# A change to a kernel

A Trainium2 kernel in raw Bass. Each change is traced through the code before it is run; then its result is given, and at the end why.

## The inputs

From the reference program:

~~~python
D_MODEL = 2048
BATCH = 1
SEQ = 256
DEPTH = 2
N_DIFF_HEADS = 8
DIFF_HEAD_DIM = 64
DIFF_V_DIM = 2 * DIFF_HEAD_DIM
ATTN_WIDTH = N_DIFF_HEADS * DIFF_V_DIM
CONV_WIDTH = D_MODEL - ATTN_WIDTH
CONV_K = 3
IN_PROJ_WIDTH = 3 * ATTN_WIDTH + 3 * CONV_WIDTH
D_FF = -(-8 * D_MODEL // (3 * 256)) * 256
ROPE_THETA = 10000.0
EPS = 1e-6
Q_BLOCK = 128
kernel_name = 'hybrid_diffattn_shortconv_encoder'
_drawn_inputs = setup_inputs
def setup_inputs(seed: int = 0) -> dict:
    key = jax.random.key(seed)
    ks = jax.random.split(key, 15)
    f32 = jnp.float32
    nrm = lambda k, shape, s: jax.random.normal(k, shape, f32) * s
    return {
        'x': nrm(ks[0], (BATCH, SEQ, D_MODEL), 1.0),
        'norm_mix': 1.0 + nrm(ks[1], (DEPTH, D_MODEL), 0.02),
        'w_in': nrm(ks[2], (DEPTH, D_MODEL, IN_PROJ_WIDTH), D_MODEL ** -0.5),
        'lambda_q1': nrm(ks[3], (DEPTH, DIFF_HEAD_DIM), 0.1),
        'lambda_k1': nrm(ks[4], (DEPTH, DIFF_HEAD_DIM), 0.1),
        'lambda_q2': nrm(ks[5], (DEPTH, DIFF_HEAD_DIM), 0.1),
        'lambda_k2': nrm(ks[6], (DEPTH, DIFF_HEAD_DIM), 0.1),
        'subln': 1.0 + nrm(ks[7], (DEPTH, DIFF_V_DIM), 0.02),
        'conv_w': nrm(ks[8], (DEPTH, CONV_K, CONV_WIDTH), CONV_K ** -0.5),
        'w_out': nrm(ks[9], (DEPTH, D_MODEL, D_MODEL), D_MODEL ** -0.5),
        'norm_ffn': 1.0 + nrm(ks[10], (DEPTH, D_MODEL), 0.02),
        'w_gate': nrm(ks[11], (DEPTH, D_MODEL, D_FF), D_MODEL ** -0.5),
        'w_up': nrm(ks[12], (DEPTH, D_MODEL, D_FF), D_MODEL ** -0.5),
        'w_down': nrm(ks[13], (DEPTH, D_FF, D_MODEL), D_FF ** -0.5),
        'norm_final': 1.0 + nrm(ks[14], (D_MODEL,), 0.02),
    }
def setup_inputs(seed=0):
    import zlib
    import numpy as np
    out = dict(_drawn_inputs(seed))
    spreads = {}
    factors = {'subln': 4.078, 'norm_ffn': 3.237, 'norm_final': 2.782}
    for name, (base, spread) in spreads.items():
        noise = np.random.default_rng([zlib.crc32(name.encode()), seed]).standard_normal(out[name].shape)
        drawn = base * np.exp(spread * noise) if base else spread * noise
        out[name] = __import__('jax').numpy.asarray(drawn.astype(out[name].dtype))
    for name, factor in factors.items():
        out[name] = (out[name] * factor).astype(out[name].dtype)
    return out
~~~

## The kernel

This version passes the check below. Parts that the changes do not touch are left out, as marked.

~~~python
import math
import numpy as np
from concourse import mybir
import concourse.bass as bass
F32 = mybir.dt.float32
F32R = mybir.dt.float32r
BF16 = mybir.dt.bfloat16
ALU = mybir.AluOpType
ACT = mybir.ActivationFunctionType
AX_X = mybir.AxisListType.X
P = 128
S = 256
QT = S // P
DM = 2048
DEPTH = 2
HEADS = 8
HD = 64
AW = HEADS * 2 * HD
CW = DM - AW
FF = -(-8 * DM // (3 * 256)) * 256
EPS = 1e-6
THETA = 10000.0
KT = DM // P
FT = FF // P
CT = CW // P
COLS = 512
BT = COLS // P
NCH = DM // COLS
UNIT_KT = 2
LOAD_KT = 2 * UNIT_KT
NRAW = 4
NSPLIT = 4
FINAL_UNITS = NSPLIT - 1
UNITS = KT // UNIT_KT
DUNITS = FT // UNIT_KT
FIRST_UNITS = 4
NQK = 2 * AW // COLS
NV = AW // COLS
# ... lines 39 to 44 stand in the diff
C_CONV = C_FFN + DEPTH * KT
C_SUB = C_CONV + DEPTH * 3 * CT
N_CONST = C_SUB + DEPTH
class Block:
    def __init__(self, plan, layer, name, i, by_tokens, units):
# ... lines 50 to 86 stand in the diff
    start = -(-nc.sbuf_base // 32) * 32
    end = nc.sbuf_top
    place = [start]
    def at(name, shape, dtype, offset):
        return nc.alloc_sbuf_tensor_at(name, shape, dtype, offset=offset)
# ... lines 92 to 97 left out
    raw = put("raw", [P, NRAW, LOAD_KT, COLS], F32)
    whi = put("whi", [P, NSPLIT, UNIT_KT, COLS], F32R)
    wlo = put("wlo", [P, NSPLIT, UNIT_KT, COLS], F32R)
    resid = put("resid", [P, QT, DM], F32)
    xg_at = place[0]
    xg = put("xg", [P, KT, 2 * S], F32R)
    shared = place[0]
    hidden = put("hidden", [P, FT, 2 * S], F32R)
    shared_end = place[0]
    ev = put("ev", [P, BT, S], F32)
# ... lines 108 to 152 left out
    lambdas = at("lambdas", [P, DEPTH, 2, 2, HD], F32, lam_at)
    lam_prod = at("lam_prod", [P, DEPTH * 2, HD], F32, lam_at + 4 * DEPTH * 4 * HD)
    lam_sum = at("lam_sum", [P, DEPTH * 2], F32, lam_at + 4 * DEPTH * 6 * HD)
# ... lines 156 to 167 stand in the diff
    first_half_landed = [sem(f"first_half_landed{k}") for k in range(FIRST_UNITS)]
    x_t_landed = [sem(f"x_t_landed{k}") for k in range(UNITS)]
# ... lines 170 to 175 left out
    gain_landed = sem("gain_landed")
    stored = sem("stored")
    stored_2 = sem("stored_2")
    tile_done = sem("tile_done")
    unit_taken = sem("unit_taken")
# ... lines 181 to 186 left out
    hi_ready = sem("hi_ready")
# ... lines 188 to 193 left out
    hidden_turned = sem("hidden_turned")
# ... lines 195 to 197 left out
    probs_done = sem("probs_done")
    wt_copied = sem("wt_copied")
# ... lines 200 to 205 stand in the diff
    set_up = sem("set_up")
    warm_set = sem("warm_set")
# ... lines 208 to 220 left out
    w_step = sem("w_step")
# ... lines 222 to 227 stand in the diff
    stage_step = sem("stage_step")
# ... lines 229 to 232 left out
    lo_bits = lambda ap: ap.bitcast(F32)
    def over_tiles(ap):
# ... lines 235 to 240 stand in the diff
        return (C_FFN if norm % 2 else C_MIX) + norm // 2 * KT + tile
    with nc.Block() as block:
        @block.sync
        def _(sp):
            x_v = x.rearrange("o (q p) n -> p (o q) n", p=P)
            def load_x_t(k):
                tiles = slice(UNIT_KT * k, UNIT_KT * (k + 1))
                sp.dma_start(x_t[:, tiles, :], x_t_d[:, tiles, :]).then_inc(x_t_landed[k], 16)
            def load_by_tile(k):
                slot, half = k // 2, k % 2
# ... lines 251 to 267 stand in the diff
                load_by_tile(k)
# ... lines 269 to 273 left out
            sp.dma_start(ident[:], ident_d).then_inc(ident_landed, 16)
            for q in range(QT):
                sp.dma_start(resid[:, q, :], x_v[:, q, :]).then_inc(x_landed[q], 16)
# ... lines 277 to 284 stand in the diff
            sp.wait_ge(stored, 16 * QT)
        @block.gpsimd
        def _(pool):
# ... lines 288 to 290 left out
            def swap(layer, c):
                blk = at_block[layer, "qk", c]
                pool.wait_ge(bank_free, blk.tile0 + BT)
# ... lines 294 to 341 left out
            for q in range(QT):
                pool.wait_ge(ms_ready, 2 * DEPTH + q + 1)
                pool.tensor_tensor(rms_tok[:, q:q + 1], mean_sq[:, q:q + 1], neg_half[:, q:q + 1], ALU.pow
# ... lines 345 to 363 stand in the diff
                for j in range(BT):
                    act.wait_ge(tile_done, blk.tile0 + j + 1)
                    act.activation(ev[:, j, :], bank[blk.bank(j)][:, S:2 * S], ACT.Copy).then_inc(low_copied, 1)
            def squares(norm, c):
                for q in range(QT):
                    if norm == 0:
                        act.wait_ge(x_landed[q], 16)
                    else:
                        act.wait_ge(bank_free, chunk_source(norm, c).tile0 + q + 1)
                    before = norm * QT * NCH + QT * c + q
                    if before > 0:
                        act.wait_ge(squared, before)
                    act.activation(unused_squares[:], resid[:, q, cols_of(c)], ACT.Square,
                                   accum_out=sq_sum[:, q, c:c + 1]).then_inc(squared, 1)
# ... lines 378 to 382 left out
            def split_by_tile(k):
                slot, half = k // 2, k % 2
# ... lines 385 to 388 left out
            def normed(norm, c):
                for i in range(BT):
                    t = BT * c + i
                    g = gain_column(norm, t)
                    act.wait_ge(x_turned, (norm - 1) * KT + t + 1)
                    act.activation(xg[:, t, 0:S], XT[i][:, 0:S], ACT.Copy, scale=consts[:, g:g + 1]).then_inc(xg_hi, 1)
# ... lines 395 to 411 left out
                        act.wait_ge(bank_free, at_block[layer, "gu", g - 1].tile0 + q + 1)
# ... lines 413 to 415 left out
            def hidden_out(layer, g):
                for i in range(2):
                    t = 2 * g + i
                    act.wait_ge(hidden_turned, layer * FT + t + 1)
                    act.activation(hidden[:, t, 0:S], XT[t % BT][:, 0:S], ACT.Copy).then_inc(hidden_hi, 1)
# ... lines 421 to 431 left out
            def head_squares(layer, h):
                act.wait_ge(heads_mixed, layer * HEADS + (h + 1))
                for q in range(QT):
                    last = act.activation(o_tok[:, q, :], MIX[:, P * q:P * (q + 1)], ACT.Square,
# ... lines 436 to 448 left out
            for layer in range(DEPTH):
                mix, ffn = 2 * layer, 2 * layer + 1
                blk = at_block[layer, "qk", 0]
                if layer == 0:
# ... lines 453 to 456 left out
                    for k in range(FIRST_UNITS, UNITS):
                        first_normed(k)
# ... lines 459 to 468 stand in the diff
                act.dma_start(cos_r[:], tables_d[0]).then_inc(tables_landed, 16)
# ... lines 470 to 537 left out
                blk = at_block[layer, "gu", 0]
                split(blk, 0, 2)
                squares(ffn, NCH - 1)
# ... lines 541 to 565 stand in the diff
                act.wait_ge(gained, QT * (NCH - 1) + q + 1)
                act.activation(resid[:, q, DM // 2:DM], resid[:, q, DM // 2:DM], ACT.Copy, scale=rms_tok[:, q:q + 1]
                               ).then_inc(out_ready_2, 1)
                act.wait_ge(out_ready_2, q + 1)
                act.dma_start(out[0, P * q:P * (q + 1), DM // 2:DM], resid[:, q, DM // 2:DM]).then_inc(stored_2, 16)
            act.wait_ge(stored_2, 16 * QT)
        @block.vector
        def _(dve):
# ... lines 574 to 582 stand in the diff
                    dve.wait_ge(low_copied, blk.low0 + j + 1)
                    dve.tensor_tensor(dst, bank[blk.bank(j)][:, 0:S], ev[:, j, :], ALU.add).then_inc(bank_free, 1)
            def rotate(layer, c):
                n = layer * NQK + c
                tiles = qk[:, c * BT:(c + 1) * BT, :]
# ... lines 588 to 590 left out
                dve.tensor_tensor(other[:], other[:], over_tiles(sin_r[:]), ALU.mult).then_inc(rope_step, 1)
# ... lines 592 to 598 stand in the diff
                    dve.tensor_tensor(at_c, bank[blk.bank(q)][:], at_c, ALU.add).then_inc(bank_free, 1)
            def first_low_parts(k):
                for t in range(UNIT_KT * k, UNIT_KT * (k + 1)):
                    g = gain_column(0, t)
                    dve.wait_ge(xg_hi, t + 1)
                    dve.scalar_tensor_tensor(xg[:, t, S:2 * S], x_t[:, t, :], consts[:, g:g + 1],
                                             lo_bits(xg[:, t, 0:S]), ALU.mult, ALU.subtract).then_inc(xg_ready, 1)
            def split_by_tile(k):
                slot, half = k // 2, k % 2
# ... lines 608 to 610 left out
                dve.wait_ge(hi_ready, k + 1)
                dve.tensor_tensor(wlo[:, k, 1], raw[:, slot, UNIT_KT * half + 1, :], lo_bits(whi[:, k, 1]),
                                  ALU.subtract).then_inc(weights_ready, 1)
            def low_parts(norm, c):
                for i in range(BT):
                    t = BT * c + i
                    g = gain_column(norm, t)
                    dve.wait_ge(xg_hi, norm * KT + t + 1)
                    dve.scalar_tensor_tensor(xg[:, t, S:2 * S], XT[i][:, 0:S], consts[:, g:g + 1],
                                             lo_bits(xg[:, t, 0:S]), ALU.mult, ALU.subtract).then_inc(xg_ready, 1)
# ... lines 621 to 707 left out
            def hidden_products(layer, g):
                blk = at_block[layer, "gu", g]
                if layer + g > 0:
                    dve.wait_ge(hidden_turned, layer * FT + 2 * g)
                for q in range(QT):
                    dve.wait_ge(silu_done, (layer * NGU + g) * QT + q + 1)
                    dve.scalar_tensor_tensor(ev[:, QT + q, :], bank[blk.bank(q)][:, S:2 * S], rms_tok[:, q:q + 1],
                                             ev[:, q, :], ALU.mult, ALU.mult).then_inc(bank_free, 1)
            def hidden_low(layer, g):
                for i in range(2):
                    t = 2 * g + i
                    dve.wait_ge(hidden_hi, layer * FT + t + 1)
                    dve.tensor_tensor(hidden[:, t, S:2 * S], XT[t % BT][:, 0:S], lo_bits(hidden[:, t, 0:S]),
                                      ALU.subtract).then_inc(hidden_ready, 1)
# ... lines 722 to 741 left out
            def final_gains(c):
                dve.wait_ge(gain_landed, 16)
                for q in range(QT):
                    at_c = resid[:, q, cols_of(c)]
                    dve.wait_ge(squared, 2 * DEPTH * QT * NCH + QT * c + q + 1)
                    dve.tensor_tensor(at_c, at_c, final_gain[:, cols_of(c)], ALU.mult).then_inc(gained, 1)
# ... lines 748 to 750 left out
            for layer in range(DEPTH):
                mix, ffn = 2 * layer, 2 * layer + 1
                blk = at_block[layer, "qk", 0]
                if layer == 0:
# ... lines 755 to 758 left out
                    for k in range(FIRST_UNITS, UNITS):
# ... lines 760 to 769 stand in the diff
                    norm_spread(layer)
# ... lines 771 to 863 left out
                add_residual(at_block[layer, "out", NCH - 1])
                split(blk, 2, 4)
                low_parts(ffn, NCH - 1)
# ... lines 867 to 890 stand in the diff
                dve.wait_ge(tile_done, blk.tile0 + q + 1)
                dve.tensor_tensor(resid[:, q, at_c], bank[blk.bank(q)][:], resid[:, q, at_c], ALU.add
                                  ).then_inc(bank_free, 1)
                dve.wait_ge(squared, 2 * DEPTH * QT * NCH + QT * (NCH - 1) + q + 1)
                dve.reduce_sum(mean_sq[:, q:q + 1], sq_sum[:, q, :], AX_X).then_inc(ms_step, 1)
                dve.wait_ge(ms_step, 2 * DEPTH + q + 1)
# ... lines 897 to 900 left out
                dve.wait_ge(rms_ready, 2 * DEPTH + q + 1)
                dve.tensor_scalar(resid[:, q, 0:DM // 2], resid[:, q, 0:DM // 2], rms_tok[:, q:q + 1], None, ALU.mult
                                  ).then_inc(out_ready, 1)
# ... lines 904 to 910 stand in the diff
            def products(blk, ks, moving, halves=range(UNIT_KT)):
                if halves[-1] == UNIT_KT - 1:
                    for k in ks:
                        unit_there(blk, k)
                for pair in range(0, BT, 2):
# ... lines 916 to 920 left out
                    for k in ks:
                        for i in halves:
                            kt = UNIT_KT * k + i
                            final = k == blk.units - 1 and i == UNIT_KT - 1
# ... lines 925 to 927 left out
                            for j in js:
                                done = pe.matmul(b[j][:, 0:S], wlo[:, blk.slot(k), i, w[j]], moving[:, kt, 0:S],
                                                 start=False, stop=final, skip_group_check=True)
                                if final:
                                    done.then_inc(tile_done, 1)
                        if pair == BT - 2 and k < blk.units - 1 and halves[-1] == UNIT_KT - 1:
                            done.then_inc(unit_taken, 1)
            def products_by_tokens(blk, ks, standing, order=range(FT)):
                for k in ks:
# ... lines 937 to 943 stand in the diff
                            n = UNIT_KT * k + i
                            kt = order[n]
                            x_hi = standing[:, kt, P * q:P * (q + 1)]
# ... lines 947 to 959 stand in the diff
            def turn_x(norm, c):
                pe.wait_ge(bank_free, chunk_source(norm, c).tile0 + QT)
                for i in range(BT):
                    t = BT * c + i
                    if c > 0:
                        pe.wait_ge(xg_ready, norm * KT + t - BT + 1)
                    for q in range(QT):
                        done = pe.transpose(XT[i][:, P * q:P * (q + 1)], resid[:, q, P * t:P * (t + 1)], ident[:])
                    done.then_inc(x_turned, 1)
# ... lines 969 to 1013 left out
            def turn_hidden(layer, g):
                pe.wait_ge(bank_free, at_block[layer, "gu", g].tile0 + QT)
                if g > 1:
                    pe.wait_ge(hidden_ready, layer * FT + 2 * (g - 1))
                for i in range(2):
                    for q in range(QT):
                        done = pe.transpose(XT[(2 * g + i) % BT][:, P * q:P * (q + 1)],
                                            ev[:, QT + q, P * i:P * (i + 1)], ident[:])
                    done.then_inc(hidden_turned, 1)
            def normed_there(norm, k):
                pe.wait_ge(xg_ready, norm * KT + UNIT_KT * (k + 1))
            pe.wait_ge(warm_set, 1)
            keep_busy(13)
            for layer in range(DEPTH):
                mix_norm, ffn = 2 * layer, 2 * layer + 1
                blk = at_block[layer, "qk", 0]
                if layer == 0:
# ... lines 1031 to 1035 left out
                    for k in range(FIRST_UNITS, UNITS - 2):
                        normed_there(0, k)
                        products(blk, [k], xg)
                    normed_there(0, UNITS - 1)
# ... lines 1040 to 1047 stand in the diff
                    normed_there(mix_norm, UNITS - 1)
                    products(blk, [UNITS - 2, UNITS - 1], xg)
# ... lines 1050 to 1119 left out
                for g in range(1, NGU):
                    blk = at_block[layer, "gu", g]
                    for k in range(UNITS):
# ... lines 1123 to 1143 stand in the diff
    from concourse.bass_utils import run_bass_kernel_spmd
    arr = np.ascontiguousarray
# ... lines 1146 to 1161 left out
    half = HD // 2
# ... lines 1163 to 1176 left out
~~~

## The check

Each version is built for the chip and then run in the instruction-level simulator with its race detector on. The run must end, and the outputs must be finite and agree with the reference within bounds. A version can fail by a data race, a semaphore race, a deadlock, NaN or inf, wrong values, a read of memory that it has not written, or a refusal by the build. The simulator fills memory that was never written with NaN and refuses most reads of bytes that still belong to an earlier tile.

## Change 1, to the kernel above

~~~diff
--- before.py
+++ after.py
@@ -39,6 +39,16 @@
 NG = CW // COLS
 NGU = 2 * FF // COLS
 NORMS = 2 * DEPTH + 1
+SEVEN_QUADS = 8
+FORM_BATCH = 2
+PLAIN_TAIL = (DUNITS - 2, DUNITS - 1)
+TURNS = [
+    [(None, (8,)), (None, (9,)), (None, (10,)), (0, (11,)), (None, (12,)), (1, (13,)), (None, (14,)), (2, (15,)),
+     (None, (16,)), (3, (17,)), (None, (18,)), (4, (19,)), (None, (6,)), (5, (7,)), (None, PLAIN_TAIL)],
+    [(None, (8,)), (None, (9,))] + [(k, (10 + k,)) for k in range(SEVEN_QUADS)]
+    + [(None, (18,)), (None, (19,)), (None, PLAIN_TAIL)],
+]
+LAST_TURNS = TURNS[1][:-2] + [(None, (19,) + PLAIN_TAIL)]
 OUT_ORDER = [0, 1, 2, 3, 4, 5, 8, 9, 10, 11, 6, 7, 12, 13, 14, 15]
 C_MIX = 0
 C_FFN = C_MIX + DEPTH * KT
@@ -50,37 +60,87 @@
         self.layer, self.name, self.i = layer, name, i
         self.by_tokens, self.units = by_tokens, units
         self.tiles = QT if by_tokens else BT
-        self.unit0, self.tile0, self.low0 = plan.units, plan.tiles, plan.lows
-        plan.units += units
+        self.tile0, self.low0 = plan.tiles, plan.lows
         plan.tiles += self.tiles
         plan.lows += 0 if by_tokens else BT
-        self.taken0 = plan.taken
-        plan.taken += units - 1
+        self.load, self.split = {}, {}
+        self.first_unit = None
     def slot(self, k):
-        return (self.unit0 + k) % NSPLIT
+        return self.split[k] % NSPLIT
     def raw(self, k):
-        return (self.unit0 + k) // 2 % NRAW, (self.unit0 + k) % 2
+        return self.load[k] // 2 % NRAW, self.load[k] % 2
     def landed(self, k):
-        return 16 * ((self.unit0 + k) // 2 // NRAW + 1)
+        return 16 * (self.load[k] // 2 // NRAW + 1)
     def bank(self, j):
         return (self.tile0 + j) % BT
+class Quad:
+    def __init__(self, pair, k):
+        self.pair, self.k = pair, k
+        self.split = []
+    def slot(self, n):
+        return self.split[n] % NSPLIT
+    def raw(self):
+        return self.load // 2 % NRAW
+    def landed(self):
+        return 16 * (self.load // 2 // NRAW + 1)
+class Pair:
+    def __init__(self, plan, number, blocks, turns):
+        self.number, self.blocks, self.turns = number, blocks, turns
+        self.quads = {}
+        for quad, ks in turns:
+            if quad is not None:
+                q = self.quads[quad] = Quad(self, quad)
+                q.number = plan.quads
+                plan.quads += 1
+                q.load = plan.loads
+                plan.loads += 2
+                q.split += [plan.split_unit(q.load), plan.split_unit(q.load)]
+            for b in blocks:
+                for k in ks:
+                    plan.unit(b, k)
+            if quad is not None:
+                q.split += [plan.split_unit(q.load), plan.split_unit(q.load)]
+        self.sums_taken = plan.taken[max(q.split[-1] for q in self.quads.values())][1]
 class Plan:
     def __init__(self):
-        self.units = self.tiles = self.lows = self.taken = 0
+        self.loads = self.tiles = self.lows = self.units_taken = self.quads = 0
+        self.taken = []
+        self.last_split = {}
         self.blocks = []
         self.by = {}
+        self.pairs = {}
         for layer in range(DEPTH):
             for name, n, by_tokens, units in (("qk", NQK, False, UNITS), ("v", NV, True, UNITS),
                                               ("gate", 3 * NG, False, UNITS), ("out", NCH, True, UNITS),
                                               ("gu", NGU, True, UNITS), ("down", NCH, True, DUNITS)):
+                made = []
                 for i in range(n):
                     b = Block(self, layer, name, i, by_tokens, units)
                     self.by[layer, name, i] = b
-                    self.blocks.append(b)
-    def owner(self, unit):
-        for b in self.blocks:
-            if unit < b.unit0 + b.units:
-                return b, unit - b.unit0
+                    made.append(b)
+                    if name != "down":
+                        self.blocks.append(b)
+                        for k in range(units):
+                            self.unit(b, k)
+                    elif i % 2:
+                        turns = LAST_TURNS if layer == DEPTH - 1 and i == NCH - 1 else TURNS[i // 2]
+                        pair = Pair(self, layer * NCH // 2 + i // 2, made[-2:], turns)
+                        self.pairs[layer, i // 2] = pair
+                        self.blocks.append(pair)
+    def split_unit(self, load, block=None, last=False):
+        if last:
+            self.taken.append(("tile", block.tile0 + block.tiles))
+        else:
+            self.units_taken += 1
+            self.taken.append(("unit", self.units_taken))
+        self.last_split[load // 2] = len(self.taken) - 1
+        return len(self.taken) - 1
+    def unit(self, block, k):
+        if block.first_unit is None:
+            block.first_unit = k
+        block.load[k] = self.loads
+        self.loads += 1
+        block.split[k] = self.split_unit(block.load[k], block, k == block.units - 1)
 def build_program(nc, x, x_t_d, w_in, w_out, w_gu, w_down, consts_d, lambdas_d, tables_d, ident_d, gain_d, out):
     plan = Plan()
     at_block = plan.by
@@ -156,12 +216,17 @@
     lam_exp = at("lam_exp", [P, DEPTH * 2], F32, lam_at + 4 * DEPTH * 6 * HD + 32)
     lam_dif = at("lam_dif", [P, DEPTH], F32, lam_at + 4 * DEPTH * 6 * HD + 64)
     x_t = at("x_t", [P, KT, S], F32, gates_at)
+    form_hi = at("form_hi", [P, SEVEN_QUADS, 4, P], F32R, xg_at)
+    form_lo = at("form_lo", [P, SEVEN_QUADS, 4, P], F32R, xg_at + 4 * SEVEN_QUADS * 4 * P)
+    form_sum = at("form_sum", [P, SEVEN_QUADS, 4, P], F32, xg_at + 4 * SEVEN_QUADS * 4 * P)
     final_gain = at("final_gain", [P, DM], F32, xg_at)
     bank = [nc.alloc_psum_tensor(f"bank{i}", [P, COLS], F32) for i in range(8)]
     SCORE = [bank[4], bank[5]]
     TURN = bank[6]
     MIX = bank[7]
     XT = [bank[4 + i] for i in range(BT)]
+    SUM_A, SUM_AH, SUM_BHA, SUM_BH = bank[4], bank[5], bank[6], bank[7]
+    F_E, F_S3, F_S2, F_S4 = range(4)
     RMS = bank[6]
     sem = nc.alloc_semaphore
     raw_landed = [[sem(f"raw_landed{i}_{half}") for half in range(2)] for i in range(NRAW)]
@@ -200,6 +265,8 @@
     o_squared = sem("o_squared")
     o_hi = sem("o_hi")
     out_ready_2 = sem("out_ready_2")
+    form_his = sem("form_his")
+    sum_copied = sem("sum_copied")
     weights_ready = sem("weights_ready")
     first_half_ready = sem("first_half_ready")
     bank_free = sem("bank_free")
@@ -222,6 +289,10 @@
     o_scaled = sem("o_scaled")
     o_ready = sem("o_ready")
     hidden_ready = sem("hidden_ready")
+    weight_sums = sem("weight_sums")
+    form_step = sem("form_step")
+    forms_ready = sem("forms_ready")
+    fold_step = sem("fold_step")
     gained = sem("gained")
     out_ready = sem("out_ready")
     rms_ready = sem("rms_ready")
@@ -235,6 +306,9 @@
         return ap.unsqueeze(1).to_broadcast([P, BT, S])
     def cols_of(c):
         return slice(COLS * c, COLS * (c + 1))
+    FORM_STEPS, FOLD_STEPS = 4, 6
+    def batch_number(layer, b):
+        return layer * (SEVEN_QUADS // FORM_BATCH) + b
     def chunk_source(norm, c):
         return at_block[(norm - 1) // 2, "out" if norm % 2 else "down", c]
     def gain_column(norm, tile):
@@ -251,17 +325,33 @@
                 for i, landed in ((0, first_half_landed[k]), (1, raw_landed[slot][half])):
                     sp.dma_start(raw[:, slot, UNIT_KT * half + i, :], w_in[0, 0, :, UNIT_KT * k + i, :]
                                  ).then_inc(landed, 16)
+            def place_free(number):
+                if number >= NRAW:
+                    sp.wait_ge(weights_ready, plan.last_split[number - NRAW] + 1)
             def load(blk, k):
-                number, half = (blk.unit0 + k) // 2, k % 2
+                number, half = blk.load[k] // 2, blk.load[k] % 2
                 slot = number % NRAW
-                if number >= NRAW and half == 0:
-                    sp.wait_ge(weights_ready, 2 * (number - NRAW) + 2)
+                if half == 0:
+                    place_free(number)
                 src, first = {"qk": (w_in, 0), "v": (w_in, NQK), "gate": (w_in, NQK + NV), "out": (w_out, 0),
                               "gu": (w_gu, 0), "down": (w_down, 0)}[blk.name]
                 t = UNIT_KT * k
                 t = OUT_ORDER[t] if blk.name == "out" else t
                 sp.dma_start(raw[:, slot, UNIT_KT * half:UNIT_KT * (half + 1), :],
                              src[blk.layer, first + blk.i, :, t:t + UNIT_KT, :]).then_inc(raw_landed[slot][half], 16)
+            def load_quad(quad):
+                place_free(quad.load // 2)
+                for half, blk in enumerate(quad.pair.blocks):
+                    sp.dma_start(raw[:, quad.raw(), UNIT_KT * half:UNIT_KT * (half + 1), :],
+                                 w_down[blk.layer, blk.i, :, UNIT_KT * quad.k:UNIT_KT * (quad.k + 1), :]
+                                 ).then_inc(raw_landed[quad.raw()][half], 16)
+            def load_pair(pair):
+                for quad, ks in pair.turns:
+                    if quad is not None:
+                        load_quad(pair.quads[quad])
+                    for blk in pair.blocks:
+                        for k in ks:
+                            load(blk, k)
             first, second = plan.blocks[:2]
             for k in range(FIRST_UNITS):
                 load_x_t(k)
@@ -277,8 +367,11 @@
             for k in range(UNITS // 2, UNITS):
                 load(second, k)
             for blk in plan.blocks[2:]:
-                for k in range(blk.units):
-                    load(blk, k)
+                if isinstance(blk, Pair):
+                    load_pair(blk)
+                else:
+                    for k in range(blk.units):
+                        load(blk, k)
             for q in range(QT):
                 sp.wait_ge(out_ready, q + 1)
                 sp.dma_start(out[0, P * q:P * (q + 1), 0:DM // 2], resid[:, q, 0:DM // 2]).then_inc(stored, 16)
@@ -345,19 +438,50 @@
                                    ).then_inc(rms_ready, 1)
         @block.scalar
         def _(act):
+            def split_free(n):
+                if n >= NSPLIT:
+                    kind, count = plan.taken[n - NSPLIT]
+                    act.wait_ge(tile_done if kind == "tile" else unit_taken, count)
             def split(blk, first, last):
                 for k in range(first, last):
-                    unit = blk.unit0 + k
                     slot, half = blk.raw(k)
                     act.wait_ge(raw_landed[slot][half], blk.landed(k))
-                    if unit >= NSPLIT:
-                        prior, i = plan.owner(unit - NSPLIT)
-                        if i == prior.units - 1:
-                            act.wait_ge(tile_done, prior.tile0 + prior.tiles)
-                        else:
-                            act.wait_ge(unit_taken, prior.taken0 + i + 1)
+                    split_free(blk.split[k])
                     act.activation(whi[:, blk.slot(k)], raw[:, slot, half * UNIT_KT:(half + 1) * UNIT_KT, :],
                                    ACT.Copy).then_inc(hi_ready, 1)
+            def split_first(quad):
+                r = quad.raw()
+                act.wait_ge(raw_landed[r][0], quad.landed())
+                split_free(quad.split[0])
+                act.activation(whi[:, quad.slot(0)], raw[:, r, 0:2, :], ACT.Copy).then_inc(hi_ready, 1)
+                act.wait_ge(raw_landed[r][1], quad.landed())
+                split_free(quad.split[1])
+                act.activation(whi[:, quad.slot(1), 0], raw[:, r, 2, :], ACT.Copy).then_inc(hi_ready, 1)
+            def split_second(quad):
+                r = quad.raw()
+                act.wait_ge(weight_sums, 3 * quad.number + 2)
+                split_free(quad.split[2])
+                act.activation(whi[:, quad.slot(2)], raw[:, r, 2:4, :], ACT.Copy).then_inc(hi_ready, 1)
+                act.wait_ge(weight_sums, 3 * quad.number + 3)
+                split_free(quad.split[3])
+                act.activation(whi[:, quad.slot(3)], raw[:, r, 0:2, :], ACT.Copy).then_inc(hi_ready, 1)
+            def turn(pair, n):
+                quad, ks = pair.turns[n]
+                if quad is not None:
+                    split_first(pair.quads[quad])
+                for blk in pair.blocks:
+                    for k in ks:
+                        split(blk, k, k + 1)
+                if quad is not None:
+                    split_second(pair.quads[quad])
+            def form_high(layer, b):
+                quads = slice(FORM_BATCH * b, FORM_BATCH * (b + 1))
+                act.wait_ge(form_step, FORM_STEPS * (batch_number(layer, b) + 1))
+                act.activation(form_hi[:, quads], form_sum[:, quads], ACT.Copy).then_inc(form_his, 1)
+            def sum_out(pair):
+                act.wait_ge(unit_taken, pair.sums_taken)
+                act.wait_ge(form_step, FORM_STEPS * batch_number(pair.number // 2, 3 + pair.number % 2))
+                act.activation(ev[:, 0:2, :].rearrange("p h s -> p (h s)"), SUM_A[:], ACT.Copy).then_inc(sum_copied, 1)
             def low_halves(blk, ev_free=None):
                 if ev_free is not None:
                     act.wait_ge(ev_free[0], ev_free[1])
@@ -459,10 +583,15 @@
                         split(blk, k, k + 1)
                     act.dma_start(lambdas[:], lambdas_d).then_inc(lam_landed, 16)
                 else:
-                    split(blk, 0, 2)
-                    squares(mix, NCH - 1)
-                    split(blk, 2, 4)
-                    normed(mix, NCH - 1)
+                    split(blk, 0, 1)
+                    normed(mix, 1)
+                    split(blk, 1, 2)
+                    squares(mix, 2)
+                    squares(mix, 3)
+                    split(blk, 2, 3)
+                    normed(mix, 2)
+                    split(blk, 3, 4)
+                    normed(mix, 3)
                     split(blk, 4, UNITS)
                 if layer > 0:
                     act.wait_ge(tile_done, at_block[layer, "qk", 0].tile0)
@@ -541,25 +670,46 @@
                 split(blk, 2, 4)
                 normed(ffn, NCH - 1)
                 split(blk, 4, UNITS)
-                for g in range(1, NGU + 1):
-                    blk = at_block[layer, "gu", g] if g < NGU else at_block[layer, "down", 0]
+                for g in range(1, NGU):
+                    blk = at_block[layer, "gu", g]
                     split(blk, 0, 2)
                     silu(layer, g - 1)
                     split(blk, 2, 4)
                     hidden_out(layer, g - 1)
-                    split(blk, 4, 5)
-                    split(blk, 5, blk.units)
-                for d in range(1, NCH):
-                    blk = at_block[layer, "down", d]
-                    split(blk, 0, 2)
-                    if layer == DEPTH - 1 and d == 1:
-                        act.wait_ge(tile_done, at_block[layer, "down", 0].tile0)
-                        act.dma_start(final_gain[:], gain_d).then_inc(gain_landed, 16)
-                    squares(ffn + 1, d - 1)
-                    split(blk, 2, 4)
-                    if layer < DEPTH - 1:
-                        normed(ffn + 1, d - 1)
-                    split(blk, 4, blk.units)
+                    split(blk, 4, UNITS)
+                pair = plan.pairs[layer, 0]
+                turn(pair, 0)
+                silu(layer, NGU - 1)
+                turn(pair, 1)
+                hidden_out(layer, NGU - 1)
+                turn(pair, 2)
+                form_high(layer, 0)
+                for n in range(3, 7):
+                    turn(pair, n)
+                form_high(layer, 1)
+                for n in range(7, 11):
+                    turn(pair, n)
+                form_high(layer, 2)
+                for n in range(11, 15):
+                    turn(pair, n)
+                sum_out(pair)
+                pair = plan.pairs[layer, 1]
+                turn(pair, 0)
+                squares(ffn + 1, 0)
+                squares(ffn + 1, 1)
+                turn(pair, 1)
+                form_high(layer, 3)
+                for n in range(2, 11):
+                    turn(pair, n)
+                sum_out(pair)
+                if layer < DEPTH - 1:
+                    turn(pair, 11)
+                    turn(pair, 12)
+                    normed(ffn + 1, 0)
+                else:
+                    act.dma_start(final_gain[:], gain_d).then_inc(gain_landed, 16)
+                    turn(pair, 11)
+                    squares(ffn + 1, 2)
             squares(2 * DEPTH, NCH - 1)
             for q in range(QT):
                 act.wait_ge(rms_ready, 2 * DEPTH + q + 1)
@@ -574,9 +724,76 @@
             def split(blk, first, last):
                 for k in range(first, last):
                     slot, half = blk.raw(k)
-                    dve.wait_ge(hi_ready, blk.unit0 + k + 1)
+                    dve.wait_ge(hi_ready, blk.split[k] + 1)
                     dve.tensor_tensor(wlo[:, blk.slot(k)], raw[:, slot, half * UNIT_KT:(half + 1) * UNIT_KT, :],
                                       lo_bits(whi[:, blk.slot(k)]), ALU.subtract).then_inc(weights_ready, 1)
+            def split_quad(quad, n, tiles):
+                into = slice(0, tiles.stop - tiles.start)
+                dve.wait_ge(hi_ready, quad.split[n] + 1)
+                dve.tensor_tensor(wlo[:, quad.slot(n), into], raw[:, quad.raw(), tiles, :],
+                                  lo_bits(whi[:, quad.slot(n), into]), ALU.subtract).then_inc(weights_ready, 1)
+            def turn(pair, n):
+                number, ks = pair.turns[n]
+                units = [(blk, k) for blk in pair.blocks for k in ks]
+                if number is None:
+                    for blk, k in units:
+                        split(blk, k, k + 1)
+                    return
+                quad = pair.quads[number]
+                o, a, b, h = (raw[:, quad.raw(), i, :] for i in range(4))
+                step = 3 * quad.number
+                split_quad(quad, 0, slice(0, 2))
+                split_quad(quad, 1, slice(2, 3))
+                dve.wait_ge(weights_ready, quad.split[0] + 1)
+                dve.tensor_tensor(raw[:, quad.raw(), 1:4:2, :], raw[:, quad.raw(), 1:3, :],
+                                  h.unsqueeze(1).to_broadcast([P, 2, COLS]), ALU.add).then_inc(weight_sums, 1)
+                split(units[0][0], units[0][1], units[0][1] + 1)
+                dve.wait_ge(weight_sums, step + 1)
+                dve.tensor_tensor(b, b, a, ALU.add).then_inc(weight_sums, 1)
+                split(units[1][0], units[1][1], units[1][1] + 1)
+                dve.wait_ge(weight_sums, step + 2)
+                dve.tensor_tensor(o, o, b, ALU.add).then_inc(weight_sums, 1)
+                split_quad(quad, 2, slice(2, 4))
+                split_quad(quad, 3, slice(0, 2))
+            def form_sums(layer, b):
+                n = FORM_STEPS * batch_number(layer, b)
+                quads = slice(FORM_BATCH * b, FORM_BATCH * (b + 1))
+                tiles = slice(UNIT_KT * FORM_BATCH * b, UNIT_KT * FORM_BATCH * (b + 1))
+                sums = form_sum[:, quads]
+                if b == 0:
+                    dve.wait_ge(hidden_turned, (layer + 1) * FT)
+                    dve.wait_ge(tile_done, at_block[layer, "down", 0].tile0)
+                dve.tensor_tensor(ev[:], lo_bits(hidden[:, tiles, 0:S]), lo_bits(hidden[:, tiles, S:2 * S]), ALU.add
+                                  ).then_inc(form_step, 1)
+                tok = ev[:].rearrange("p (k u) (h s) -> p k (u h) s", u=UNIT_KT, h=QT)
+                dve.wait_ge(form_step, n + 1)
+                dve.tensor_tensor(sums[:, :, F_E:F_S3 + 1], tok[:, :, 1:3], tok[:, :, 3:4].to_broadcast([P, FORM_BATCH, 2, P]),
+                                  ALU.subtract).then_inc(form_step, 1)
+                dve.wait_ge(form_step, n + 2)
+                dve.tensor_tensor(sums[:, :, F_S2], sums[:, :, F_E], tok[:, :, 2], ALU.add).then_inc(form_step, 1)
+                dve.wait_ge(form_step, n + 3)
+                dve.tensor_tensor(sums[:, :, F_S4], tok[:, :, 0], sums[:, :, F_S2], ALU.subtract).then_inc(form_step, 1)
+            def form_low(layer, b):
+                quads = slice(FORM_BATCH * b, FORM_BATCH * (b + 1))
+                dve.wait_ge(form_his, batch_number(layer, b) + 1)
+                dve.tensor_tensor(form_lo[:, quads], form_sum[:, quads], lo_bits(form_hi[:, quads]), ALU.subtract
+                                  ).then_inc(forms_ready, 1)
+            def fold(pair):
+                left, right = (cols_of(b.i) for b in pair.blocks)
+                n = FOLD_STEPS * pair.number
+                two = ev[:].rearrange("p (i h) s -> p i (h s)", i=2)
+                dve.wait_ge(unit_taken, pair.sums_taken)
+                dve.tensor_tensor(resid[:, 0, left], SUM_A[:], resid[:, 0, left], ALU.add).then_inc(fold_step, 1)
+                dve.wait_ge(sum_copied, pair.number + 1)
+                dve.tensor_tensor(two[:, 0], two[:, 0], SUM_BHA[:], ALU.subtract).then_inc(fold_step, 1)
+                dve.wait_ge(fold_step, n + 2)
+                dve.tensor_tensor(two[:, 1], SUM_BH[:], two[:, 0], ALU.add).then_inc(fold_step, 1)
+                dve.wait_ge(fold_step, n + 3)
+                dve.tensor_tensor(resid[:, 1, left], resid[:, 1, left], two[:, 1], ALU.add).then_inc(fold_step, 1)
+                dve.tensor_tensor(two, SUM_AH[:].unsqueeze(1).to_broadcast([P, 2, COLS]), two, ALU.add
+                                  ).then_inc(fold_step, 1)
+                dve.wait_ge(fold_step, n + 5)
+                dve.tensor_tensor(resid[:, :, right], resid[:, :, right], two, ALU.subtract).then_inc(fold_step, 1)
             def sums(blk, qk_block=None):
                 for j in range(BT):
                     dst = ev[:, j, :] if qk_block is None else qk[:, qk_block * BT + j, :]
@@ -592,7 +809,9 @@
                 dve.tensor_tensor(tiles, tiles, over_tiles(cos_r[:]), ALU.mult).then_inc(rope_step, 1)
                 dve.wait_ge(rope_step, n * 2 + 2)
                 dve.tensor_tensor(tiles, tiles, other[:], ALU.add).then_inc(rope_done, 1)
-            def add_residual(blk):
+            def add_residual(blk, pair=None):
+                if pair is not None:
+                    dve.wait_ge(fold_step, FOLD_STEPS * (pair.number + 1))
                 for q in range(QT):
                     at_c = resid[:, q, cols_of(blk.i)]
                     dve.wait_ge(tile_done, blk.tile0 + q + 1)
@@ -760,10 +979,14 @@
                         first_low_parts(k)
                         split(blk, k, k + 1)
                 else:
-                    split(blk, 0, 2)
-                    add_residual(at_block[layer - 1, "down", NCH - 1])
-                    split(blk, 2, 4)
-                    low_parts(mix, NCH - 1)
+                    split(blk, 0, 1)
+                    low_parts(mix, 1)
+                    split(blk, 1, 2)
+                    add_residual(at_block[layer - 1, "down", 3])
+                    split(blk, 2, 3)
+                    low_parts(mix, 2)
+                    split(blk, 3, 4)
+                    low_parts(mix, 3)
                     split(blk, 4, 5)
                     norm_sums(mix)
                     split(blk, 5, 7)
@@ -867,24 +1090,58 @@
                 split(blk, 4, 5)
                 norm_sums(ffn)
                 split(blk, 5, UNITS)
-                for g in range(1, NGU + 1):
-                    blk = at_block[layer, "gu", g] if g < NGU else at_block[layer, "down", 0]
+                for g in range(1, NGU):
+                    blk = at_block[layer, "gu", g]
                     split(blk, 0, 2)
                     hidden_products(layer, g - 1)
                     split(blk, 2, 4)
                     hidden_low(layer, g - 1)
-                    split(blk, 4, 5)
-                    split(blk, 5, blk.units)
-                for d in range(1, NCH):
-                    blk = at_block[layer, "down", d]
-                    split(blk, 0, 2)
-                    add_residual(at_block[layer, "down", d - 1])
-                    split(blk, 2, 4)
-                    if layer < DEPTH - 1:
-                        low_parts(ffn + 1, d - 1)
-                    else:
-                        final_gains(d - 1)
-                    split(blk, 4, blk.units)
+                    split(blk, 4, UNITS)
+                pair = plan.pairs[layer, 0]
+                turn(pair, 0)
+                hidden_products(layer, NGU - 1)
+                turn(pair, 1)
+                hidden_low(layer, NGU - 1)
+                form_sums(layer, 0)
+                turn(pair, 2)
+                form_low(layer, 0)
+                for n in range(3, 6):
+                    turn(pair, n)
+                form_sums(layer, 1)
+                turn(pair, 6)
+                form_low(layer, 1)
+                for n in range(7, 10):
+                    turn(pair, n)
+                form_sums(layer, 2)
+                turn(pair, 10)
+                form_low(layer, 2)
+                for n in range(11, 15):
+                    turn(pair, n)
+                fold(pair)
+                add_residual(pair.blocks[0], pair)
+                prior, pair = pair, plan.pairs[layer, 1]
+                turn(pair, 0)
+                add_residual(prior.blocks[1])
+                form_sums(layer, 3)
+                turn(pair, 1)
+                form_low(layer, 3)
+                for n in range(2, 11):
+                    turn(pair, n)
+                fold(pair)
+                if layer < DEPTH - 1:
+                    turn(pair, 11)
+                    turn(pair, 12)
+                    low_parts(ffn + 1, 0)
+                    add_residual(pair.blocks[0], pair)
+                else:
+                    left, right = pair.blocks
+                    split(left, 19, DUNITS)
+                    final_gains(0)
+                    split(right, 19, 20)
+                    final_gains(1)
+                    split(right, 20, DUNITS)
+                    add_residual(left, pair)
+                    final_gains(2)
             blk = at_block[DEPTH - 1, "down", NCH - 1]
             at_c = cols_of(NCH - 1)
             for q in range(QT):
@@ -904,7 +1161,7 @@
         @block.tensor
         def _(pe):
             def unit_there(blk, k):
-                pe.wait_ge(weights_ready, blk.unit0 + k + 1)
+                pe.wait_ge(weights_ready, blk.split[k] + 1)
             def tile_free(blk, j):
                 if blk.tile0 + j >= BT:
                     pe.wait_ge(bank_free, blk.tile0 + j + 1 - BT)
@@ -937,7 +1194,7 @@
                     unit_there(blk, k)
                 for q in range(QT):
                     b = bank[blk.bank(q)]
-                    if ks[0] == 0:
+                    if ks[0] == blk.first_unit:
                         tile_free(blk, q)
                     for k in ks:
                         for i in range(UNIT_KT):
@@ -947,13 +1204,61 @@
                             x_lo = standing[:, kt, S + P * q:S + P * (q + 1)]
                             w_hi, w_lo = whi[:, blk.slot(k), i, :], wlo[:, blk.slot(k), i, :]
                             final = n == UNIT_KT * blk.units - 1
-                            pe.matmul(b[:], x_hi, w_hi, start=(n == 0), stop=False)
+                            pe.matmul(b[:], x_hi, w_hi, start=(n == UNIT_KT * blk.first_unit), stop=False)
                             pe.matmul(b[:], x_hi, w_lo, start=False, stop=False)
                             done = pe.matmul(b[:], x_lo, w_hi, start=False, stop=final)
                         if final:
                             done.then_inc(tile_done, 1)
                         elif q == QT - 1:
                             done.then_inc(unit_taken, 1)
+            def product(into, stand, quad, n, i, start=False, stop=False):
+                x_hi, x_lo = stand
+                w_hi, w_lo = whi[:, quad.slot(n), i, :], wlo[:, quad.slot(n), i, :]
+                pe.matmul(into[:], x_hi, w_hi, start=start, stop=False)
+                pe.matmul(into[:], x_hi, w_lo, start=False, stop=False)
+                return pe.matmul(into[:], x_lo, w_hi, start=False, stop=stop)
+            def seven_parts(quad):
+                numbers = [number for number, _ in quad.pair.turns if number is not None]
+                def tokens(t, q):
+                    return hidden[:, t, P * q:P * (q + 1)], hidden[:, t, S + P * q:S + P * (q + 1)]
+                def form(f):
+                    return form_hi[:, quad.k, f, :], form_lo[:, quad.k, f, :]
+                return quad.k == numbers[0], quad.k == numbers[-1], tokens, form
+            def first_products(layer, quad):
+                first, last, tokens, form = seven_parts(quad)
+                left, right = quad.pair.blocks
+                t = UNIT_KT * quad.k
+                pe.wait_ge(forms_ready, batch_number(layer, quad.k // FORM_BATCH) + 1)
+                if first and quad.pair.number % 2:
+                    pe.wait_ge(fold_step, FOLD_STEPS * quad.pair.number)
+                elif first:
+                    pe.wait_ge(hidden_ready, (layer + 1) * FT)
+                pe.wait_ge(weights_ready, quad.split[0] + 1)
+                product(bank[left.bank(0)], tokens(t, 0), quad, 0, 0)
+                product(SUM_A, tokens(t + 1, 0), quad, 0, 1, first, last).then_inc(unit_taken, 1)
+                pe.wait_ge(weights_ready, quad.split[1] + 1)
+                product(bank[right.bank(0)], form(F_S4), quad, 1, 0).then_inc(unit_taken, 1)
+            def second_products(layer, quad):
+                first, last, tokens, form = seven_parts(quad)
+                left, right = quad.pair.blocks
+                t = UNIT_KT * quad.k
+                pe.wait_ge(weights_ready, quad.split[2] + 1)
+                product(SUM_BHA, form(F_S2), quad, 2, 0, first, last)
+                product(SUM_BH, form(F_S3), quad, 2, 1, first, last).then_inc(unit_taken, 1)
+                pe.wait_ge(weights_ready, quad.split[3] + 1)
+                product(bank[left.bank(1)], tokens(t, 1), quad, 3, 0)
+                product(SUM_AH, form(F_E), quad, 3, 1, first, last).then_inc(unit_taken, 1)
+            def turn(layer, pair, n):
+                number, ks = pair.turns[n]
+                if number is not None:
+                    first_products(layer, pair.quads[number])
+                for blk in pair.blocks:
+                    for k in ks:
+                        if pair.number % 2 == 0:
+                            pe.wait_ge(hidden_ready, layer * FT + UNIT_KT * (k + 1))
+                        products_by_tokens(blk, [k], hidden)
+                if number is not None:
+                    second_products(layer, pair.quads[number])
             def keep_busy(times):
                 for _ in range(times):
                     pe.matmul(bank[BT - 1][:], unused_squares[:, 0:P], unused_squares[:], start=True, stop=True)
@@ -1040,8 +1345,12 @@
                     products(blk, [UNITS - 2, UNITS - 1], xg)
                 else:
                     products(blk, [0, 1], xg)
-                    turn_x(mix_norm, NCH - 1)
-                    for k in range(2, UNITS - 2):
+                    turn_x(mix_norm, 2)
+                    products(blk, [2], xg)
+                    turn_x(mix_norm, 3)
+                    products(blk, [3], xg)
+                    for k in range(4, UNITS - 2):
+                        normed_there(mix_norm, k)
                         products(blk, [k], xg)
                         if k == 4:
                             spread_rms(layer)
@@ -1123,21 +1432,31 @@
                         products_by_tokens(blk, [k], xg)
                         if k == 1:
                             turn_hidden(layer, g - 1)
-                for d in range(NCH):
-                    blk = at_block[layer, "down", d]
-                    final = layer == DEPTH - 1 and d == NCH - 1
-                    for k in range(DUNITS - FINAL_UNITS if final else DUNITS):
-                        if d == 0:
-                            pe.wait_ge(hidden_ready, layer * FT + UNIT_KT * (k + 1))
-                        products_by_tokens(blk, [k], hidden)
-                        if k == 1 and d == 0:
-                            turn_hidden(layer, NGU - 1)
-                        elif k == 1 and layer < DEPTH - 1:
-                            turn_x(ffn + 1, d - 1)
-                    if final:
-                        products_by_tokens(blk, list(range(DUNITS - FINAL_UNITS, DUNITS)), hidden)
+                pair = plan.pairs[layer, 0]
+                turn(layer, pair, 0)
+                turn_hidden(layer, NGU - 1)
+                for n in range(1, len(pair.turns)):
+                    turn(layer, pair, n)
+                pair = plan.pairs[layer, 1]
                 if layer < DEPTH - 1:
-                    normed_there(ffn + 1, 5)
+                    for n in range(12):
+                        turn(layer, pair, n)
+                    pe.wait_ge(fold_step, FOLD_STEPS * (pair.number + 1))
+                    turn_x(ffn + 1, 0)
+                    left, right = pair.blocks
+                    for k in PLAIN_TAIL:
+                        products_by_tokens(left, [k], hidden)
+                    turn_x(ffn + 1, 1)
+                    for k in PLAIN_TAIL:
+                        products_by_tokens(right, [k], hidden)
+                    normed_there(ffn + 1, 3)
+                else:
+                    for n in range(11):
+                        turn(layer, pair, n)
+                    left, right = pair.blocks
+                    for k in range(DUNITS - FINAL_UNITS, DUNITS):
+                        products_by_tokens(left, [k], hidden)
+                    products_by_tokens(right, list(range(DUNITS - FINAL_UNITS, DUNITS)), hidden)
 def kernel(x, norm_mix, w_in, lambda_q1, lambda_k1, lambda_q2, lambda_k2, subln, conv_w, w_out, norm_ffn,
            w_gate, w_up, w_down, norm_final):
     import concourse.bacc as bacc
~~~

### Trace

1. Hunks in order.
- Constants: quads, TURNS, PLAIN_TAIL.
- form_hi, form_lo and form_sum go over xg; SUM_* name banks 4-7.
- Semaphores: form_his, sum_copied, weight_sums, form_step, forms_ready, fold_step.
- SP: place_free, load_quad, load_pair.
- ACT: split_free, split_first, split_second, form_high, sum_out, new layer-1 opening, down section.
- DVE: split_quad, turn, form_sums, form_low, fold, add_residual(pair), down section.
- PE: product, first_products, second_products, turn, new turn_x placement.

2. Coverage. FF=5632, FT=44, DUNITS=22, tail (20,21). TURNS[0] has 15 turns: quads 0..5, plain 6..21. TURNS[1] has 13 turns: quads 0..7, plain 8..21. LAST_TURNS has 12 and ends with (19,20,21). Every K unit appears once per pair.

3. Is the algebra right? Call the raw tiles o=B11, a=B21, b=B12, h=B22. Step one gives tile1=a+h, tile3=b+h. Then b becomes a+b+h and o becomes o+a+b+h. The `(u h)` order gives tok0=A11, tok1=A21, tok2=A12, tok3=A22. So E=A21-A22, S3=A12-A22, S2=E+A12, S4=A11-S2.
- Left q0: A11·o + A12·a.
- Left q1: A21(o+a+b+h) + S3(b+h) + A12·a - S2(a+b+h) = A21·o + A22·a.
- Right q0: S4·b - A12·a + S2(a+b+h) - E(a+h) = A11·b + A12·h.
- Right q1: minus (SUM_BH + SUM_A - SUM_BHA + SUM_AH) = A21·b + A22·h.
All four match the plain product, including the final subtract in `fold`.

4. In-place weight sums. The first writes tiles 1 and 3 while h is tile 3; its second half reads h[j] before writing h[j]. Were the old bytes consumed? `dve.wait_ge(weights_ready, quad.split[0] + 1)` covers tile 1, and hi_ready for split[1] covers ACT's read of tile 2 and, through ACT's second raw_landed wait, the arrival of tile 3. The b and o updates wait for steps +1 and +2. ACT rereads after 3n+2 and 3n+3, which match the three increments per quad.

5. Numbering. The plan makes s0, s1, left, right, s2, s3. ACT, DVE and PE each visit them in that order. PE increments unit_taken once per split, after the last matmul using that slot; a block's final unit increments tile_done instead, as `taken` records. Loads come in twos per turn, so a quad starts on an even load. For LAST_TURNS the order is L19,L20,L21,R19,R20,R21 in SP, ACT, DVE and PE alike. place_free waits for the last split of the slot's previous holder, so even the raw tiles changed in place are finished with.

6. PSUM starts. A down block's first_unit is 8, so start is at n=16 and tile_free at ks[0]==8. Quads come later and add with start=False. The four down tiles are consecutive, hence four different banks of 0-3. SUM banks start on the pair's first quad: quad 0 at turn 3, or turn 2 in the second pair. Before that PE waits hidden_ready (layer+1)*FT or fold_step 6*number, so earlier XT or SUM readers are finished.

7. Form memory. xg is 16*512*4=32768 bytes; form_hi is 16384 and form_lo/form_sum share the next 16384, an exact fit. form_low overwrites form_sum elementwise after form_his. Is xg still read? For b==0, `dve.wait_ge(tile_done, at_block[layer, "down", 0].tile0)` ends all gate/up readers. ev's transposes end at hidden_turned (layer+1)*FT. Shapes [P,2,2,128] agree.

8. Form timing. Quad 0 needs batch 0, made before turn 3; quad 2 at turn 7 needs batch 1, done after turn 6; quad 4 at turn 11 needs batch 2, done after turn 10; quads 6 and 7 need batch 3, after turn 1 of the second pair. Each is ahead of its consumer on ACT and DVE.

9. Deadlock at pair edges. Pair 0 turn 0: R8 needs banks freed by hidden_products of the last gu, which DVE issues after splitting L8 and R8; those slots need only gu units 4 and 5. Pair 1 turn 0: R8 waits for add_residual(prior.blocks[1]), which follows two splits needing only the earlier left tail. Layer-0 tail: L19,R19,L20,L21,R20,R21, where R21 needs only R19; low_parts(0) can therefore run before turn_x(1). `normed_there(ffn + 1, 3)` waits for chunk 1, which ACT and DVE serve after one layer-1 split whose slot is already free.

10. products [0,1] need xg tiles 0-3 and down 2 and 3 freed; DVE adds down 3 after split(1,2). turn_x(2), products [2], turn_x(3), products [3] follow; these two products use chunk 1 tiles only. Later units gain `normed_there(mix_norm, k)`. The squared counts stay 0,1,2,3.

11. Fold dependencies. ev is written by sum_out after all form_step reads (12 or 16 per layer) and is read after sum_copied. DVE steps wait n+2, n+3, n+5; add_residual waits for all six. Each op has at most one PSUM tensor. final_gain overlaps form_hi quads 0-3, but its DMA follows sum_out's wait for the last quad. F32R outputs feed the matmuls.

12. Are two engines on one bank? ACT's sum_out reads SUM_A after `unit_taken`; DVE's first fold op reads SUM_A after the same wait, before sum_copied. Nothing orders these reads. In pair 0, R21's slot needs s3 and DVE still has a 1024-element subtraction to do, so they probably miss each other. In pair 1, R18's slot needs only R17, so both may be released together by s3. The Trainium skill's PSUM page counts simultaneous ACT and DVE reads of one bank and quadrant as a collision. Neither read changes bytes, so a checker looking for conflicting writes would stay quiet; the printed lines do not decide which kind the check uses.

13. Later users. turn_x writes banks 4-7 only after fold_step reaches 6*(number+1), and normed writes xg after that. qk's ev users follow through bank_free. Left-out lines are assumed free of the removed unit0.

14. Weighing. Algebra, numbering, lifetimes and progress all close. The riskiest new access is the double read of SUM_A in step 12; its values are safe, with `dve.wait_ge(sum_copied, pair.number + 1)` ordering ev and fold_step ordering the next write of the bank. The forecast is a pass, with a PSUM bank conflict on that read pair as the main alternative.

Verdict before the run: it passes the check (chance of passing: 66 in 100).

### Result

The version failed with a data race.

~~~text
PsumBankConflict: PSUM bank conflict (core 0): DVE READ(bank4) and the earlier Activation READ(bank4) both use PSUM bank 4, partitions 0-31, and nothing orders them: the earlier instruction is Activation instruction #638 and engine DVE is only synchronized with Activation instructions through #637.
Prior Instruction I-3210 : ACT Activation wait:S[form_step]>=12 out=[dt.float32@ev_55_set:[[1024, 128], [1, 512]]] in=[dt.float32@bank4_set:[[512, 128], [1, 512]], 0, 1, 0] func=ActivationFunctionType.Copy  update:S[sum_copied]++1
Current Instruction I-6753 : DVE TensorTensor wait:S[unit_taken]>=318 out=[dt.float32@resid_52_set:[[4096, 128], [1, 512]]] in=[dt.float32@bank4_set:[[512, 128], [1, 512]], dt.float32@resid_52_set:[[4096, 128], [1, 512]]] op=AluOpType.add  update:S[fold_step]++1
~~~

## Trying a fix

Step 12 found this. Bank 4 is `SUM_A`; Activation instruction I-3210, waiting for `form_step` 12, is pair 0's copy in `sum_out`, and DVE's I-6753, waiting for `unit_taken` 318, is `fold`'s first addition. The repair places `sum_copied` ahead of that addition.

~~~diff
--- before.py
+++ after.py
@@ -784,6 +784,6 @@
                 two = ev[:].rearrange("p (i h) s -> p i (h s)", i=2)
                 dve.wait_ge(unit_taken, pair.sums_taken)
+                dve.wait_ge(sum_copied, pair.number + 1)
                 dve.tensor_tensor(resid[:, 0, left], SUM_A[:], resid[:, 0, left], ALU.add).then_inc(fold_step, 1)
-                dve.wait_ge(sum_copied, pair.number + 1)
                 dve.tensor_tensor(two[:, 0], two[:, 0], SUM_BHA[:], ALU.subtract).then_inc(fold_step, 1)
                 dve.wait_ge(fold_step, n + 2)
~~~

Both waits now precede DVE's first read of `SUM_A`, so ACT's read has completed in all four pairs. The number of increments is unchanged. ACT's `sum_out` needs only `unit_taken` and `form_step`, both reached without the same pair's `fold`, so no cycle arises. The remaining risk is a later fault that the early stop hid, in the second pair, the changed layer opening or left-out lines. Chance of passing: 77 in 100.

The patched version failed with a data race.

~~~text
RaceCondition: Single-core race (core 0)
WRITE(ev_55) without proper synchronization with prior op READ(ev_55) which is DVE instruction #740, but this WRITE is only synchronized with DVE instructions through #739.
Prior Instruction I-6759 : DVE TensorTensor wait:S[fold_step]>=3 out=[dt.float32@resid_52_set+2048:[[4096, 128], [1, 512]]] in=[dt.float32@resid_52_set+2048:[[4096, 128], [1, 512]], dt.float32@ev_55_set+512:[[1024, 128], [1, 512]]] op=AluOpType.add  update:S[fold_step]++1
Current Instruction I-6760 : DVE TensorTensor out=[dt.float32@ev_55_set:[[1024, 128], [1, 1024]]] in=[dt.float32@bank5_set:[[512, 128], [0, 2], [1, 512]], dt.float32@ev_55_set:[[1024, 128], [1, 1024]]] op=AluOpType.add  update:S[fold_step]++1
~~~

### A second try, on top of the first

The bank 4 conflict is gone; another fault that it hid now shows in the same `fold`. The fourth addition, DVE instruction I-6759 (#740), waits for `fold_step` 3 and reads `two[:, 1]`, which is `ev` from element 512. The fifth, I-6760, writes all 1024 elements of `two` and carries no wait of its own, so it is ordered only through #739, the third addition, by the earlier `n + 3`. Change 1 added this unordered pair. Issue order on DVE does not supply the order that the check asks for. The fourth addition raises `fold_step` to `n + 4`, so the fifth has to wait for that count. The sixth already waits for `n + 5`. In `form_sums`, the rewrites of `ev` follow the previous batch through `form_his`, or `fold` through `add_residual`.

~~~diff
--- before.py
+++ after.py
@@ -791,4 +791,5 @@
                 dve.wait_ge(fold_step, n + 3)
                 dve.tensor_tensor(resid[:, 1, left], resid[:, 1, left], two[:, 1], ALU.add).then_inc(fold_step, 1)
+                dve.wait_ge(fold_step, n + 4)
                 dve.tensor_tensor(two, SUM_AH[:].unsqueeze(1).to_broadcast([P, 2, COLS]), two, ALU.add
                                   ).then_inc(fold_step, 1)
~~~

The first four additions each raise `fold_step` once, so `n + 4` is reachable and covers the last read of `ev` before its overwrite. No count changes and no other engine is involved, so no cycle arises. Recounting the weight sums, the form steps and the folds of all four pairs finds no other unordered reuse. The second pair, the final gains and layer 1's opening have probably not yet run, and they carry the remaining risk. Chance of passing: 80 in 100.

The patched version passed the check.

The passing run confirms both waits together; the first alone had already removed the bank conflict, and the patched version was not run on a chip. The patch cures the bank conflict, removes the race that the check reports on `ev`, and keeps the change. It gives up the overlap of ACT's copy with DVE's first `SUM_A` read. "The first four additions" is false: the second operation is `ALU.subtract`. For the same reason #739 and #740, which the second try calls the third and fourth additions, are the third and fourth operations of `fold`. No other place needs mending. `fold`'s `unit_taken` wait is now redundant, since `sum_out` waits for the same count.

## Why change 1 failed

The deciding rule is on the Trainium skill's PSUM page: two engines on one bank and quadrant collide, reads against reads included. A common TensorE semaphore releases both readers and orders neither. Before the change `fold` and `sum_out` did not exist, and where ACT and DVE both read an `XT` bank in the printed lines, DVE first waited for `xg_hi` or `hidden_hi`, which ACT's read raises.

The second fault has its own rule: the check does not count issue order on VectorE as order between a read and a later overwrite. A wait for a semaphore count that covers the read, or an explicit drain between the two, is needed.

A chip would be harmed by the first fault whenever the reads overlap: the page measured a collision error and wrong data for ScalarE and VectorE reads. How often they overlap here was not measured. Whether a chip could meet the second fault is not shown: the VectorE queue is strictly in order, and the Trainium skill's VectorE page measures stale data on one engine for a read after a write, while this is a write after a read. The `n + 4` wait may therefore do no more than satisfy the check.

The trace in hindsight. Step 12 found the exact pair and wrote "Nothing orders these reads", then let it go with "a checker looking for conflicting writes would stay quiet". It added that the printed lines do not decide which kind of checker is used, and so had no ground for favouring the quiet one in the forecast. The same step had cited the skill's statement that such reads collide. "Probably miss each other" rested on timing, not on a wait, and the message fired on pair 0, where that was argued.

Step 14 then called the values "safe", which contradicts the page's wrong data on colliding reads, and forecast a pass.

Step 11 listed the waits n+2, n+3 and n+5 and did not examine the overwrite of `two[:, 1]` after the fourth operation reads it, so step 14's claim that lifetimes close was false by the check's rule. The first try left that gap too, and its run failed there; the patched version adds `n + 4` and passes. The slot counts in steps 9 and 12 recount correctly.

To carry over. When a change lets ScalarE and VectorE both read one quadrant of one PSUM bank after the same TensorE semaphore, look for a wait that orders the two readers; an unordered read pair there is a fault. In a chain on VectorE, this check also wants a wait that covers each read, or an explicit drain, before a later instruction writes the same bytes.
